# Layer with latent attention, gated linear attention, gated embedding and final norm

A Trainium2 kernel in Tile, and a series of changes to it. Each change is traced through the code, then its result is given.

The kernel runs one layer on 1024 tokens by 1024 features: input projections, a gated linear attention branch (`gla`), a latent attention branch with rotary keys and queries (`make_pair`, `scores`), an output projection, a gated embedding and a final norm. Operands of the large products are split into a high and a low part, and `mm3` accumulates three matmuls per contraction step in PSUM; ScalarE and VectorE evacuate the result into SBUF. Long-lived tiles come from numbered slots that `alloc` takes from a first-in list and `drop` returns, while short-lived ones rotate under the tags `t2` and `g2` and spilled ones go to DRAM scratch such as `d_rq`. Generators such as `stream`, `gla` and `make_pair` interleave independent work in the code. The framework derives the waits from each tile's reads and writes, and `add_manual_dep` adds issue order where accumulation groups share a PSUM bank.

## The inputs

The reference program's inputs, by name, type and shape:

~~~text
x: float32 [1, 1024, 1024]
p: float32 [1, 1, 1024, 256]
positions: int32 [1, 1024]
norm_in_g: float32 [1, 1024]
w_in: float32 [1, 1024, 4784]
q_norm_g: float32 [1, 384]
w_uq: float32 [1, 384, 768]
kv_norm_g: float32 [1, 256]
w_ukv: float32 [1, 256, 1024]
w_gk_up: float32 [1, 16, 256]
b_gk: float32 [1, 256]
gla_norm_g: float32 [1, 128]
w_mla_br: float32 [1, 512, 1024]
w_gla_br: float32 [1, 512, 1024]
w_out: float32 [1, 1024, 1024]
w_ple: float32 [1, 256, 1024]
ple_norm_g: float32 [1, 1024]
ple_gate_norm_g: float32 [1, 1024]
w_ple_gate: float32 [1, 1024, 1024]
final_norm_g: float32 [1024]
~~~

## The kernel

This version passes the check below. Parts that the changes do not touch are left out, as marked.

~~~python
import math
import numpy as np
import concourse.bass as bass
import concourse.tile as tile
from concourse import mybir
F32 = mybir.dt.float32
F32R = mybir.dt.float32r
I32 = mybir.dt.int32
AF = mybir.ActivationFunctionType
ALU = mybir.AluOpType
PSUM = bass.MemoryType.PSUM
DRAM = bass.MemoryType.DRAM
P = 128
S = 1024
D = 1024
HALF = 512
EPS = 1e-6
HEADS = 8
SCALE = (64 + 32) ** -0.5
NSLOT = 35
NMORE = 4
NTMP = 6
NG = 6
V_IN, V_Q, V_KV, V_BGK, V_GLA, V_PLE, V_PG, V_FIN = 0, 8, 11, 13, 15, 16, 24, 32
NVEC = 40
C_ID, C_GM, C_CM, C_RST, C_FREQ, C_SGN = 0, 128, 256, 1280, 1792, 1793
NCST = 1795
MAGIC = 12582912.0
TWO_PI = 2.0 * math.pi
def _pieces(v):
    a = np.float64(v)
    out = []
    for _ in range(2):
        m, e = math.frexp(a)
        p = math.ldexp(round(math.ldexp(m, 12)), e - 12)
        out.append(p)
        a = a - p
    out.append(float(np.float32(a)))
    return out
def hybrid_kernel(tc, a, out):
    nc = tc.nc
    from contextlib import ExitStack
    with ExitStack() as ctx:
        sp = ctx.enter_context(tc.tile_pool(name="slots", bufs=1))
        cp = ctx.enter_context(tc.tile_pool(name="cst", bufs=1))
        tp = ctx.enter_context(tc.tile_pool(name="tmp", bufs=NTMP))
        sm = ctx.enter_context(tc.tile_pool(name="small", bufs=4))
        dr = ctx.enter_context(tc.tile_pool(name="scratch", bufs=1, space=DRAM))
        free = list(range(NSLOT))
        held = {}
        pools = [sp, None]
        count = [0]
        def uid(name):
            count[0] += 1
            return f"{name}_{count[0]}"
        def alloc(dt=F32, name="t"):
            i = free.pop(0)
            t = pools[i >= NSLOT].tile([P, S], dt, tag=f"s{i}", name=uid(name))
            held[id(t)] = (i, t)
            return t
        def drop(*ts):
            for t in ts:
                if id(t) in held:
                    i, _ = held.pop(id(t))
                    free.append(i)
        def big(dt, name):
            return sp.tile([P, 8 * S], dt, tag="big", name=name)
        def t2(name, dt=F32):
            return tp.tile([P, HALF], dt, tag="t2", name=uid(name))
        def small(name, w, dt=F32, bufs=4):
            return sm.tile([P, w], dt, tag=f"{name}{w}", name=uid(name), bufs=bufs)
        def f(t):
            return t.bitcast(F32)
        def hs(h):
            return slice(h * HALF, (h + 1) * HALF)
        ident = cp.tile([P, P], F32, name="ident")
        ones = cp.tile([P, P], F32, name="ones")
        wm0 = cp.tile([P, NVEC + 128], F32, name="wm0")
        vec = wm0[:, 0:NVEC]
        fs = cp.tile([P, 3], F32, name="fs")
        rx = cp.tile([P, 8], F32, name="rx")
        nc.gpsimd.memset(ones, 1.0)
        ones_r = cp.tile([P, P], F32R, name="ones_r")
        nc.scalar.activation(ones_r, ones, AF.Copy)
        warm = cp.tile([P, 1], F32, name="warm")
        nc.scalar.activation(warm, ones[:, 0:1], AF.Exp)
        def col(c):
            return vec[:, c : c + 1]
        def psum_pool(tags, ps):
            def get(tag, name="ps"):
                w, bufs = tags[tag]
                return ps.tile([P, w], F32, tag=tag, name=uid(name), bufs=bufs)
            return get
        def split(dst_hi, dst_lo, src, eng=None):
            nc.scalar.activation(dst_hi, src, AF.Copy)
            (eng or nc.vector).tensor_tensor(dst_lo, src, f(dst_hi), op=ALU.subtract)
        def split_gain(dst_hi, dst_lo, src, g):
            nc.scalar.activation(dst_hi, src, AF.Copy, scale=g)
            nc.vector.scalar_tensor_tensor(dst_lo, src, g, f(dst_hi), op0=ALU.mult, op1=ALU.subtract)
        def load_w(src, w, eng=None):
            raw = alloc(F32, "wr")
            nc.sync.dma_start(raw[:, :w], src)
            hi = alloc(F32R, "wh")
            lo = hi[:, HALF:S] if w <= HALF else alloc(F32R, "wl")
            split(hi[:, :w], lo[:, :w], raw[:, :w], eng)
            drop(raw)
            return hi, lo
        def mm3(ps, lh, ll, rh, rl, first, last):
            nc.tensor.matmul(ps, lh, rh, start=first, stop=False)
            nc.tensor.matmul(ps, lh, rl, start=False, stop=False)
            nc.tensor.matmul(ps, ll, rh, start=False, stop=last)
        def bank(get, hi, lo, w, c0, kts, xh, xl, h, evict, tag="d"):
            ps = get(tag, "d")
            n = len(kts)
            for i, kt in enumerate(kts):
                c = slice(c0 + kt * w, c0 + kt * w + w)
                mm3(ps[:w], hi[:, c], lo[:, c], xh[kt][:, hs(h)], xl[kt][:, hs(h)], i == 0, i == n - 1)
            evict(h, ps)
        def stream(get, jobs, xh, xl, primed=None, ahead=1, order=None):
            order = order or [(n, h) for n in range(len(jobs)) for h in range(2)]
            ws, todo = {}, list(dict.fromkeys(n for n, _ in order))
            if primed:
                ws[todo.pop(0)] = primed
            def fetch():
                if todo:
                    n = todo.pop(0)
                    ws[n] = load_w(jobs[n][0], jobs[n][1] * jobs[n][2])
            while len(ws) < ahead:
                fetch()
            yield
            left = dict.fromkeys(range(len(jobs)), 2)
            for n, h in order:
                src, w, nk, evict = jobs[n]
                if left[n] == 2:
                    fetch()
                bank(get, *ws[n], w, 0, range(nk), xh, xl, h, evict)
                left[n] -= 1
                if not left[n]:
                    drop(*ws.pop(n))
                yield
# ... lines 141 to 154 left out
        def newton1(dst, s1, s2, n):
            v = small("mv", 1)
            nc.vector.tensor_scalar(v, s1, s2, 0.5 / n, op0=ALU.add, op1=ALU.mult)
            yi = small("my", 1, I32)
            nc.vector.tensor_scalar(yi, v.bitcast(I32), 1, None, op0=ALU.logical_shift_right)
            nc.vector.tensor_scalar(yi, yi, -1, 1593268703 - 2**31, op0=ALU.mult, op1=ALU.add)
            y = yi.bitcast(F32)
            for it in range(3):
                t = small("mt", 1)
                nc.vector.tensor_scalar(t, y, y, v, op0=ALU.mult, op1=ALU.mult)
                o = dst if it == 2 else small("mz", 1)
                nc.vector.tensor_scalar(o, t, 1.5, y, op0=ALU.subtract, op1=ALU.mult)
                y = o
        def rstd_rows(get, tag, acc, n, r):
            pr = get(tag, "ss")
            for tb in range(8):
                nc.tensor.matmul(pr[:, tb : tb + 1], acc[:, tb * P : (tb + 1) * P], ones[:, 0:1], start=True, stop=True)
            newton(r, pr[:, :8], n, 8)
        def rstd_parts(r):
            rh, rl = small("rh", 8, F32R, bufs=2), small("rl", 8, bufs=2)
            nc.scalar.activation(rh, r, AF.Copy)
            nc.vector.tensor_tensor(rl, r, f(rh), op=ALU.subtract)
            return f(rh), rl
        def rstd_bcast(get, tag, parts, h):
            pb = get(tag, "rb")[:, :HALF]
            for i, r in enumerate(parts):
                dg = t2("dg", F32R)
                nc.vector.tensor_tensor(
                    dg.rearrange("p (t c) -> p t c", c=P),
                    ident.unsqueeze(1).to_broadcast([P, 4, P]),
                    r[:, 4 * h : 4 * h + 4].unsqueeze(2).to_broadcast([P, 4, P]),
                    op=ALU.mult,
                )
                nc.tensor.matmul(pb, ones_r, dg, start=i == 0, stop=i == 1)
            return pb
        d_e = [dr.tile([P, S], F32, name=f"d_e{m}") for m in range(8)]
        d_gm = [dr.tile([P, S], F32, name=f"d_gm{m}") for m in range(4)]
        d_ta = [dr.tile([P, S], F32, name=f"d_ta{m}") for m in range(8)]
        d_tb = [dr.tile([P, S], F32, name=f"d_tb{m}") for m in range(8)]
        d_rc = [dr.tile([1, HALF], F32, name=f"d_rc{n}") for n in range(16)]
        d_rq = [[dr.tile([P, S], F32, name=f"d_rq{g}{y}") for y in range(2)] for g in range(2)]
        d_zb = [dr.tile([P, S], F32, name=f"d_zb{m}") for m in range(8)]
        W_GQ, W_GK, W_GG, W_GM, W_MA, W_CQ, W_CKV, W_MB = 0, 2, 4, 8, 12, 20, 23, 25
        def job(i, evict):
            return (a["w_in"][i * P : (i + 1) * P, :], P, 8, evict)
# ... lines 200 to 203 left out
        gk = [gqkv[:, (2 + t) * S : (3 + t) * S] for t in range(2)]
        def vtok(tb):
            return gqkv[:, 4 * S + tb * HALF : 4 * S + (tb + 1) * HALF]
        with tc.tile_pool(name="ps0", bufs=1, space=PSUM) as ps0:
            get = psum_pool({"d": (HALF, 6), "u": (HALF, 2)}, ps0)
            def ev_misc(h, ps):
                nc.vector.tensor_tensor(kr[:, hs(h)], ps, rb[:, hs(h)], op=ALU.mult)
            def ev_q(t):
                def ev(h, ps):
                    nc.vector.scalar_tensor_tensor(gq[t][:, hs(h)], ps, 0.125, rb[:, hs(h)], op0=ALU.mult, op1=ALU.mult)
                return ev
            def ev_k(t):
                def ev(h, ps):
                    nc.vector.tensor_tensor(gk[t][:, hs(h)], ps, rb[:, hs(h)], op=ALU.mult)
                return ev
# ... lines 219 to 308 left out
            def rope_tables():
# ... lines 310 to 325 left out
                nc.vector.tensor_scalar(ang, ang, pi_f, -pi_f, op0=ALU.min, op1=ALU.max)
                nc.scalar.activation(cs[0], ang, AF.Sin, scale=0.5)
                nc.scalar.activation(cs[1], ang, AF.Sin, scale=fs[:, 1:2])
                nc.scalar.activation(kk[32:64], ang[32:64], AF.Sin, scale=fs[32:64, 2:3])
                nc.vector.tensor_tensor(cs[0], cs[0], cs[0], op=ALU.mult)
                yield
                nc.vector.tensor_scalar(cs[0], cs[0], -2.0, 1.0, op0=ALU.mult, op1=ALU.add)
                nc.vector.tensor_tensor(kr[0:32], kr[0:32], cs[0][0:32], op=ALU.mult)
                nc.vector.tensor_tensor(kk[0:32], kr[32:64], kk[32:64], op=ALU.mult)
                yield
                nc.vector.tensor_tensor(kr[0:32], kr[0:32], kk[0:32], op=ALU.add)
                split(krt[0:32], krt[32:64], kr[0:32])
                nc.scalar.activation(krt[64:96], f(krt[0:32]), AF.Copy, scale=0.5)
                nc.scalar.activation(krt[96:128], f(krt[32:64]), AF.Copy, scale=0.5)
                drop(ang, kk, kr)
                yield
            krt = alloc(F32R, "krt")
            rope = rope_tables()
            wv += [load_w(a["w_gv"][:, j * S : (j + 1) * S], S) for j in range(2, 4)]
            for tb in range(8):
                ps = get("d", "gv")
                for kt in range(8):
                    hi, lo = wv[kt // 2]
                    c = slice((kt % 2) * HALF, (kt % 2 + 1) * HALF)
                    xs = slice(tb * P, (tb + 1) * P)
                    mm3(ps, xh[kt][:, xs], xl[kt][:, xs], hi[:, c], lo[:, c], kt == 0, kt == 7)
                nc.scalar.activation(vtok(tb), ps, AF.Copy, scale=rx[:, tb : tb + 1])
                for _ in range(2):
                    next(rope, None)
            for hi, lo in wv:
                drop(hi, lo)
        with tc.tile_pool(name="psG", bufs=1, space=PSUM) as psG:
            gctx = ExitStack()
            gp = gctx.enter_context(tc.tile_pool(name="gtmp", bufs=NG))
            get = psum_pool({"d": (HALF, 3), "L": (S, 2), "u": (HALF, 1)}, psG)
            def g2(name, dt=F32):
                return gp.tile([P, HALF], dt, tag="g2", name=uid(name))
            def state_tile(t):
                return gp.tile([P, P], F32, tag=f"st{t}", name=uid("st"), bufs=6)
            sg = [alloc(F32, f"sg{m}") for m in range(4)]
            def scaled(h, ps):
                z = t2("z")
                nc.vector.tensor_tensor(z, ps, rb[:, hs(h)], op=ALU.mult)
                return z
            def halved(h, ps):
                z = t2("z")
                nc.vector.scalar_tensor_tensor(z, ps, 0.5, rb[:, hs(h)], op0=ALU.mult, op1=ALU.mult)
                return z
            def ev_gg(m):
                def ev(h, ps):
                    z, th = halved(h, ps), t2("th")
                    nc.scalar.activation(th, z, AF.Tanh)
                    nc.vector.scalar_tensor_tensor(sg[m][:, hs(h)], th, 1.0, z, op0=ALU.add, op1=ALU.mult)
                return ev
            def ev_gm(m):
                def ev(h, ps):
                    z, th = halved(h, ps), t2("th")
                    nc.scalar.activation(th, z, AF.Tanh)
                    nc.vector.scalar_tensor_tensor(z, th, 1.0, z, op0=ALU.add, op1=ALU.mult)
                    nc.sync.dma_start(d_gm[m][:, hs(h)], z)
                return ev
            def ev_t(dst):
                def ev(h, ps):
                    z = scaled(h, ps)
                    nc.scalar.activation(z, z, AF.Tanh, scale=0.5)
                    nc.sync.dma_start(dst[:, hs(h)], z)
                return ev
            lat, lat_big = {}, []
            def ev_c(nm, n):
                lat[nm] = ([None] * n, [None])
                def of(j):
                    def ev(h, ps):
                        raw, acc_ = lat[nm]
                        if not lat_big:
                            lat_big.append(big(F32, "latents"))
                        if h == 0:
                            o0 = 0 if nm == "ckv" else 3
                            acc_[0] = lat_big[0][:, o0 * S : (o0 + 1) * S]
                            raw[j] = lat_big[0][:, (o0 + 1 + j) * S : (o0 + 2 + j) * S]
                        x = raw[j][:, hs(h)]
                        nc.vector.tensor_tensor(x, ps, rb[:, hs(h)], op=ALU.mult)
                        if j == 0:
                            nc.scalar.activation(acc_[0][:, hs(h)], x, AF.Square)
                        else:
                            sq = t2("csq")
                            nc.scalar.activation(sq, x, AF.Square)
                            nc.gpsimd.tensor_tensor(acc_[0][:, hs(h)], acc_[0][:, hs(h)], sq, op=ALU.add)
# ... lines 413 to 416 left out
            def gla(t, h):
                q, k, b = gq[t][:, hs(h)], gk[t][:, hs(h)], bt[t][:, hs(h)]
                def level(B):
                    n = HALF // (2 * B)
                    def v(x):
                        return x.rearrange("p (n two b) -> p n two b", two=2, b=B)
# ... lines 423 to 431 left out
                    return r_
                def rows(hd):
                    return slice(64 * hd, 64 * hd + 64)
                def cross(L, lt, rt):
                    for c in range(4):
                        for hd in range(2):
                            cs = slice(c * P, (c + 1) * P)
                            nc.tensor.matmul(
                                L[:, hd * HALF + c * P : hd * HALF + (c + 1) * P],
                                lt[rows(hd), cs],
                                rt[rows(hd), cs],
                                start=True,
                                stop=True,
                            )
# ... lines 446 to 486 left out
                L = get("L", "L16")
# ... lines 488 to 499 left out
                for hd in range(2):
                    for c in range(4):
                        for j in (0, 64):
# ... lines 503 to 510 left out
                            )
                at8 = at.rearrange("p (c n) -> p c n", c=8)
                nc.vector.tensor_tensor(at8, L.rearrange("p (c n) -> p c n", c=8), gm16.unsqueeze(1).to_broadcast([P, 8, P]), op=ALU.mult)
                yield
                def put(L, i):
                    nc.vector.copy_predicated(
                        at8,
                        gci[:, i * P : (i + 1) * P].unsqueeze(1).to_broadcast([P, 8, P]),
                        L.rearrange("p (c n) -> p c n", c=8),
                    )
                for i, B in enumerate((8, 4, 2)):
                    r_ = level(B)
                    L = get("L", f"L{B}")
                    cross(L, r_, r_)
                    put(L, i)
                    yield
                dd, rq, rk = g2("dd"), g2("rq"), g2("rk")
                def v2(x):
                    return x.rearrange("p (n two) -> p n two", two=2)
                d0 = dd[:, 0:256]
                nc.vector.tensor_tensor(d0, v2(b)[:, :, 1], v2(b)[:, :, 0], op=ALU.subtract)
                nc.vector.tensor_scalar(d0, d0, -1280.0, None, op0=ALU.max)
                nc.scalar.activation(dd[:, 256:512], d0, AF.Exp, scale=-1.0 / 16.0)
                nc.scalar.activation(d0, d0, AF.Exp, scale=1.0 / 16.0)
                nc.gpsimd.tensor_copy(v2(rq)[:, :, 0], v2(q)[:, :, 0])
                nc.gpsimd.tensor_copy(v2(rk)[:, :, 0], v2(k)[:, :, 0])
                nc.vector.tensor_tensor(v2(rq)[:, :, 1], v2(q)[:, :, 1], d0, op=ALU.mult)
                nc.vector.tensor_tensor(v2(rk)[:, :, 1], v2(k)[:, :, 1], dd[:, 256:512], op=ALU.mult)
                L = get("L", "L1")
                cross(L, rk, rq)
                put(L, 3)
                yield
                ss = small("gss", 8)
                oss = []
                po = [get("L", "o") for _ in range(2)]
                prev = {}
                for c in range(4):
                    tb = 4 * h + c
                    cs = slice(c * P, (c + 1) * P)
                    st = states[c]
                    for part in range(2 if st is None else 3):
                        for hd in range(2):
                            k2 = hd ^ (part == 1)
                            r, hc = rows(k2), slice(hd * HALF + c * P, hd * HALF + (c + 1) * P)
                            e0 = (2 * t + hd) * P
                            lt, rt = (at[r, hc], vtok(tb)[r, e0 : e0 + P]) if part < 2 else (qe[r, cs], st[r, :])
                            i1 = nc.tensor.matmul(po[k2][:, hc], lt, rt, start=part < 2, stop=part == 2 or st is None or k2 != hd)
                            if (k2, hd) in prev:
                                tc.add_manual_dep(
                                    i1.ins,
                                    prev[k2, hd].ins.name,
                                    mybir.DependencyInfo(mybir.DependencyClass.NoSync, mybir.DependencyReason.DATA),
                                    reason="one group at a time in a bank",
                                )
                            prev[k2, hd] = i1
                for hd in range(2):
                    os_ = g2("os")
                    nc.scalar.activation(os_, po[0][:, hs(hd)], AF.Copy)
                    nc.vector.tensor_tensor(os_, po[1][:, hs(hd)], os_, op=ALU.add)
                    junk = t2("junk")
                    for c in range(4):
                        cs = slice(c * P, (c + 1) * P)
                        nc.scalar.activation(junk[:, cs], os_[:, cs], AF.Square, accum_out=ss[:, hd * 4 + c : hd * 4 + c + 1])
                    oss.append(os_)
                drop(at)
                yield
                rs = small("grs", 8)
                newton(rs, ss, 128, 8)
                yield
                for hd in range(2):
                    m = 2 * t + hd
                    os_ = oss[hd]
                    o4 = os_.rearrange("p (c n) -> p c n", c=4)
                    nc.gpsimd.tensor_tensor(o4, o4, rs[:, hd * 4 : hd * 4 + 4].unsqueeze(2).to_broadcast([P, 4, P]), op=ALU.mult)
                    pt = get("u", "oT")
                    for c in range(4):
                        nc.tensor.transpose(pt[:, c * P : (c + 1) * P], os_[:, c * P : (c + 1) * P], ident)
                    nc.vector.scalar_tensor_tensor(sg[m][:, hs(h)], pt, col(V_GLA), sg[m][:, hs(h)], op0=ALU.mult, op1=ALU.mult)
                yield
# ... lines 590 to 597 left out
            def steps():
                for h in range(2):
                    for t in range(2):
                        yield from gla(t, h)
# ... lines 602 to 608 left out
            pools[1] = ctx.enter_context(tc.tile_pool(name="slots2", bufs=1))
            free.extend(range(NSLOT, NSLOT + NMORE))
            oh, ol = [], []
            for m in range(4):
                oh.append(alloc(F32R, "oh"))
                ol.append(alloc(F32R, "ol"))
                split(oh[m], ol[m], sg[m])
                drop(sg[m])
                next(fill)
            def finish_latent(get, t1_, t2_, nm, nfeat, gcol):
                raw, (acc_,) = lat[nm]
                n = len(raw)
                ch = [alloc(F32R, "ch") for _ in range(n)]
                cl = [alloc(F32R, "cl") for _ in range(n)]
                r = small("rstd", 8)
                rstd_rows(get, t1_, acc_, nfeat, r)
                parts = rstd_parts(r)
                for h in range(2):
                    pb = rstd_bcast(get, t2_, parts, h)
                    for j in range(n):
                        xs = raw[j][:, hs(h)]
                        nc.vector.scalar_tensor_tensor(xs, xs, col(gcol + j), pb, op0=ALU.mult, op1=ALU.mult)
                        split(ch[j][:, hs(h)], cl[j][:, hs(h)], xs)
                return ch, cl
            getB = []
            def ev_yb(m):
                def ev(h, ps):
                    tb_ = t2("tb")
                    nc.sync.dma_start(tb_, d_tb[m][:, hs(h)])
                    nc.vector.scalar_tensor_tensor(tb_, tb_, 1.0, ps, op0=ALU.add, op1=ALU.mult)
                    nc.sync.dma_start(d_zb[m][:, hs(h)], tb_)
                return ev
            yb = stream(lambda *x: getB[0](*x), [(a["w_gla_br"][m * P : (m + 1) * P, :], P, 4, ev_yb(m)) for m in range(8)], oh, ol)
            for n in range(n_left - 5):
                next(fill)
            kvh, kvl = finish_latent(get, "u", "L", "ckv", 256, V_KV)
            next(fill)
            next(fill)
            next(fill)
            next(yb)
            for _ in fill:
                pass
            drop(*xh, *xl, rb)
        with tc.tile_pool(name="psB", bufs=1, space=PSUM) as psB:
            get = psum_pool({"d": (HALF, 4), "S": (HALF, 3), "o": (HALF, 1)}, psB)
            getB.append(get)
            cmask = alloc(F32, "cm")
            nc.sync.dma_start(cmask, a["cst"][:, C_CM : C_CM + S])
            wv_ = load_w(a["w_v"], S)
            for _ in range(2):
                next(yb)
            qh, ql = finish_latent(get, "o", "S", "cq", 384, V_Q)
            for _ in range(4):
                next(yb)
            qk = {}
            def rope_queries(g):
                hi, lo = load_w(a["w_qr"][g * P : (g + 1) * P, :], 384)
                def ev(h, ps):
                    t1, t_ = t2("rt"), t2("rt")
                    nc.vector.tensor_tensor(t1, ps, cs[0][:, hs(h)], op=ALU.mult)
                    nc.vector.tensor_tensor(t_[0:64], ps[64:128], cs[1][64:128, hs(h)], op=ALU.mult)
                    nc.vector.tensor_tensor(t_[64:128], ps[0:64], cs[1][0:64, hs(h)], op=ALU.mult)
                    nc.gpsimd.tensor_tensor(t1, t1, t_, op=ALU.add)
                    rh, rl = t2("rh", F32R), t2("rl", F32R)
                    split(rh, rl, t1)
                    for y, r_ in enumerate((rh, rl)):
                        nc.sync.dma_start(d_rq[g][y][:, hs(h)], f(r_))
                for h in range(2):
                    bank(get, hi, lo, P, 0, range(3), qh, ql, h, ev)
                    yield
                drop(hi, lo)
            def make_pair(pr):
                hi, lo = load_w(a["w_qk"][pr * P : (pr + 1) * P, :], 640)
                yield
                for nm in ("qh", "ql", "kh", "kl"):
                    for hn in (2 * pr, 2 * pr + 1):
                        qk[nm, hn] = alloc(F32R, nm)
                for y, nm in enumerate(("kh", "kl")):
                    nc.sync.dma_start(f(qk[nm, 2 * pr][64:96]), f(krt[32 * y : 32 * y + 32]))
                for y, nm in enumerate(("qh", "ql")):
                    d_ = d_rq[pr // 2][y].rearrange("(s h r) c -> h s r c", s=2, h=4)[2 * pr % 4]
                    for s_ in range(2):
                        nc.sync.dma_start(f(qk[nm, 2 * pr][64 + 16 * s_ : 80 + 16 * s_]), d_[s_])
                def ev(x):
                    def ev_(h, ps):
                        split(qk[x + "h", 2 * pr + 1][:, hs(h)], qk[x + "l", 2 * pr + 1][:, hs(h)], ps)
                    return ev_
                for x, c0, n, xh_, xl_ in (("q", 0, 3, qh, ql), ("k", 384, 2, kvh, kvl)):
                    for h in range(2):
                        bank(get, hi, lo, P, c0, range(n), xh_, xl_, h, ev(x))
                        yield
                    for y in range(2):
                        nm = x + "hl"[y]
                        t0, t1 = f(qk[nm, 2 * pr]), f(qk[nm, 2 * pr + 1])
                        nc.sync.dma_start(t0[0:64], t1[0:64])
                        for r in (0, 32):
                            if x == "k":
                                nc.sync.dma_start(t1[r : r + 32], f(krt[64 + 32 * y : 96 + 32 * y]))
                            else:
                                d_ = d_rq[pr // 2][y].rearrange("(s h r) c -> h s r c", s=2, h=4)[2 * pr % 4 + 1]
                                for s_ in range(2):
                                    nc.sync.dma_start(t1[r + 16 * s_ : r + 16 * s_ + 16], d_[s_])
                drop(hi, lo)
            vp = big(F32R, "vp")
            for tb in range(8):
                ps = get("d", "v")
                hi, lo = wv_
                for kt in range(2):
                    c = slice(kt * HALF, (kt + 1) * HALF)
                    xs = slice(tb * P, (tb + 1) * P)
                    mm3(ps, kvh[kt][:, xs], kvl[kt][:, xs], hi[:, c], lo[:, c], kt == 0, kt == 1)
                v4 = vp[:, tb * S : (tb + 1) * S].rearrange("p (n two e) -> p n two e", two=2, e=64)
                split(v4[:, :, 0, :], v4[:, :, 1, :], ps.rearrange("p (n e) -> p n e", e=64))
            drop(*wv_)
            for _ in rope_queries(0):
# ... lines 724 to 727 left out
            def scores(hn, hf, res):
                if hf:
                    sl = [alloc(F32, "p") for _ in range(4)]
                    views = sl
                else:
                    sl = [alloc(F32, "p") for _ in range(2)]
                    views = [sl[0][:, 896:1024], sl[1][:, 0:256], sl[0][:, 512:896], sl[0][:, 0:512]]
                den4 = small("den", 4)
                qh_, ql_, kh_, kl_ = (qk[n, hn][0 : 128 if hn % 2 else 96] for n in ("qh", "ql", "kh", "kl"))
                for qb in range(4 * hf, 4 * hf + 4):
                    w = (qb + 1) * P
                    qs = slice(qb * P, (qb + 1) * P)
                    den = den4[:, qb - 4 * hf : qb - 4 * hf + 1]
                    pt = views[qb - 4 * hf]
                    nm = 3.0e38
                    for c0 in range(0, w, HALF):
                        c = slice(c0, min(w, c0 + HALF))
# ... lines 745 to 782 left out
                def product(kb, n0, ts_):
                    vv = vp[:, kb * S + hn * P : kb * S + (hn + 1) * P]
                    nc.tensor.matmul(po[:, n0:], vv, ts_[:, n0:HALF], start=kb == 0, stop=False)
                    nc.tensor.matmul(po[:, n0:], vv, ts_[:, HALF + n0 : S], start=False, stop=kb == nk - 1)
                    drop(ts_)
# ... lines 788 to 811 left out
            def ev_ya(m):
                def ev(h, ps):
                    if h == 0:
                        mh.append(alloc(F32R, "mh"))
                        ml.append(alloc(F32R, "ml"))
                    ta, zb = t2("ta"), t2("zb")
                    nc.sync.dma_start(ta, d_ta[m][:, hs(h)])
                    nc.sync.dma_start(zb, d_zb[m][:, hs(h)])
                    nc.vector.scalar_tensor_tensor(ta, ta, 1.0, ps, op0=ALU.add, op1=ALU.mult)
                    nc.vector.tensor_tensor(ta, ta, zb, op=ALU.add)
                    split(mh[m][:, hs(h)], ml[m][:, hs(h)], ta)
                return ev
# ... lines 824 to 826 left out
            ya = stream(lambda *x: getC[-1](*x), jobs, ooh, ool, None, 2, order)
            def parts(pr, h):
                if len(ooh) == pr:
                    ooh.append(alloc(F32R, "oh"))
                    ool.append(alloc(F32R, "ol"))
                split(ooh[pr][:, hs(h)], ool[pr][:, hs(h)], og[pr][:, hs(h)])
                if h:
                    drop(og[pr])
            re_ = cp.tile([P, 8], F32, name="re")
# ... lines 836 to 864 left out
            def pump():
                if side and next(side[0], 0) == 0:
                    if side.pop(0) is yb:
                        drop(*oh, *ol)
# ... lines 869 to 920 left out
        with tc.tile_pool(name="psC", bufs=1, space=PSUM) as psC:
            get = psum_pool({"d": (HALF, 5), "t": (HALF, 3)}, psC)
            getC.append(get)
            for n, _ in enumerate(ya):
                if n == 11 - n_pre:
                    w_first = load_w(a["w_out"][0:P, :], S)
            drop(*ooh, *ool)
            gh, gl = [], []
            x2 = big(F32, "x2")
            x2m = x2.rearrange("p (t c) -> p t c", t=8)
            def ev_x2(m):
                def ev(h, ps):
                    if h == 0:
                        gh.append(alloc(F32R, "gh"))
                        gl.append(alloc(F32R, "gl"))
                    xs = t2("xr")
                    nc.sync.dma_start(xs, a["xT"][m * P : (m + 1) * P, hs(h)])
                    nc.vector.scalar_tensor_tensor(xs, ps, 0.5, xs, op0=ALU.mult, op1=ALU.add)
                    split_gain(gh[m][:, hs(h)], gl[m][:, hs(h)], xs, col(V_PG + m))
                    late.append((m, h, xs))
                return ev
            def turn():
                m, h, xs = late.pop(0)
                pt = get("t", "xt")
                for j in range(4):
                    nc.tensor.transpose(pt[:, j * P : (j + 1) * P], xs[:, j * P : (j + 1) * P], ident)
                nc.scalar.activation(x2m[:, 4 * h : 4 * h + 4, m * P : (m + 1) * P], pt.rearrange("p (t c) -> p t c", t=4), AF.Copy)
            late = []
            def load_pg(b):
                src, n = (a["w_pgA"][b * P : (b + 1) * P], 2) if b < 2 else (a["w_pgB"], 4)
                return [load_w(src[:, j * S : (j + 1) * S], S) for j in range(n)]
            wpg = [None] * 3
            jobs = [(a["w_out"][m * P : (m + 1) * P, :], P, 8, ev_x2(m)) for m in range(8)]
            for n, _ in enumerate(stream(get, jobs, mh, ml, w_first)):
                if n == 15:
                    wpg[0] = load_pg(0)
                if n > 1:
                    turn()
            turn()
            drop(*mh, *ml)
            fg = alloc(F32, "fg")
            nc.sync.dma_start(fg, a["fin_g"].to_broadcast([P, S]))
            r2 = []
            dn = cp.tile([P, 1], F32, name="dn")
            nc.gpsimd.memset(dn, D * EPS)
            for tb in range(8):
                s1, r = small("x2s", 1), small("x2r", 1, bufs=8)
                sq = alloc(F32, "sq")
                nc.scalar.activation(sq, x2m[:, tb, :], AF.Square, accum_out=s1)
                drop(sq)
                newton1(r, s1, dn, D)
                nc.vector.tensor_scalar(r, r, 0.5, None, op0=ALU.mult)
                r2.append(r)
            s3 = cp.tile([P, 32], F32, name="s3")
            QW = 256
            def block(tb, b, c0, w, et):
                bw, per = (QW, 4) if b < 2 else (HALF, 2)
                o = b * QW + c0
                ps = get("d", "pg")
                for kt in range(8):
                    hi, lo = wpg[b][kt // per]
                    c = slice((kt % per) * bw + c0, (kt % per) * bw + c0 + w)
                    xs = slice(tb * P, (tb + 1) * P)
                    mm3(ps[:, :w], gh[kt][:, xs], gl[kt][:, xs], hi[:, c], lo[:, c], kt == 0, kt == 7)
                g_ = t2("g")[:, :w]
                nc.scalar.activation(g_, ps[:, :w], AF.Tanh, scale=r2[tb])
                nc.vector.scalar_tensor_tensor(et, g_, 1.0, et, op0=ALU.add, op1=ALU.mult)
                xq = x2m[:, tb, o : o + w]
                nc.vector.scalar_tensor_tensor(xq, et, re_[:, tb : tb + 1], xq, op0=ALU.mult, op1=ALU.add)
                k = tb * 4 + b + (c0 > 0)
                nc.scalar.activation(g_, xq, AF.Square, accum_out=s3[:, k : k + 1])
            for b in range(2):
                wpg[b + 1] = load_pg(b + 1)
                for tb in range(8):
                    et = t2("et")[:, :QW]
                    nc.sync.dma_start(et, d_e[tb][:, b * QW : (b + 1) * QW])
                    block(tb, b, 0, QW, et)
                for w_ in wpg[b]:
                    drop(*w_)
            ets = []
            for tb in range(8):
                ets.append(alloc(F32, "et"))
                nc.sync.dma_start(ets[tb][:, :HALF], d_e[tb][:, HALF:S])
            for tb in range(8):
                cut = HALF if tb < 7 else 256
                k0, n = tb * 4, 2 + (tb == 7)
                if tb == 7:
                    block(tb, 2, 0, cut, ets[tb][:, 0:cut])
                s1, r = small("fs", 1), small("fr", 1)
                nc.vector.tensor_reduce(s1, s3[:, k0 : k0 + n], axis=mybir.AxisListType.X, op=ALU.add)
                nc.vector.tensor_scalar(s1, s1, D * EPS, None, op0=ALU.add)
                c0 = cut % HALF
                block(tb, 2, c0, HALF - c0, ets[tb][:, c0:HALF])
                newton1(r, s3[:, k0 + n : k0 + n + 1], s1, D)
                for h in range(2):
                    xo = x2m[:, tb, hs(h)]
                    nc.gpsimd.tensor_tensor(xo, xo, fg[:, hs(h)], op=ALU.mult)
                    if h:
                        nc.scalar.activation(xo, xo, AF.Copy, scale=r)
                    else:
                        nc.vector.tensor_scalar(xo, xo, r, None, op0=ALU.mult)
                    nc.sync.dma_start(out[tb * P : (tb + 1) * P, hs(h)], xo)
def _tiles(w, cols, width=P):
    K = w.shape[0]
    n = len(cols) // width
    w = w[:, np.asarray(cols)].reshape(K // P, P, n, width)
    return np.ascontiguousarray(w.transpose(2, 1, 0, 3).reshape(n * P, K // P * width))
def _constants():
    c = np.zeros((P, NCST), np.float32)
    c[:, C_ID : C_ID + P] = np.eye(P, dtype=np.float32)
    j, i = np.arange(P)[:, None], np.arange(P)[None, :]
    def lvl(B):
        return (j // (2 * B) == i // (2 * B)) & (j % (2 * B) < B) & (i % (2 * B) >= B)
    c[:, C_GM : C_GM + P] = lvl(64) | lvl(32) | lvl(16)
    c[:, C_CM + S - P : C_CM + S] = np.where(i <= j, 0.0, -3.0e38)
    c[:, C_RST : C_RST + HALF] = (np.arange(HALF) % P != 0).astype(np.float32)[None, :]
    r = 32
    inv = (np.float32(1.0) / (np.float32(10000.0) ** (np.arange(0, r, 2, dtype=np.float32) / np.float32(r)))).astype(np.float32)
    rows = np.arange(P)
    c[:, C_FREQ] = inv[rows % 16]
    c[:, C_SGN] = np.where(rows < 64, 1.0, -1.0)
    c[:, C_SGN + 1] = np.where(rows % 32 < 16, -1.0, 1.0)
    m = np.zeros((P, 4 * P), np.int32)
    for n, B in enumerate((8, 4, 2)):
        m[:, n * P : (n + 1) * P] = lvl(B)
    m[:, 3 * P :] = (j // 2 == i // 2) & (i >= j)
    return c, m
def _layout(inputs):
    g = {k: np.asarray(v) for k, v in inputs.items()}
    o = {}
    o["xT"] = np.ascontiguousarray(g["x"][0].T)
    o["pT"] = np.ascontiguousarray(g["p"][0, 0].T)
    o["positions"] = np.ascontiguousarray(g["positions"])
    w = g["w_in"][0]
    offs = np.concatenate([[0], np.cumsum([384, 256, 32, 512, 256, 256, 512, 16, 512, 1024, 1024])])
    seg = [np.arange(offs[n], offs[n + 1]) for n in range(11)]
    cq, ckv, kr, gm, gq, gk, gv, gl, gg, ma, mb = seg
    krs = np.concatenate([kr[16:], kr[:16]])
    w_misc = _tiles(w, np.concatenate([kr, krs, gl, gl, gl, gl]))
    o["w_in"] = _tiles(w, np.concatenate([gq, gk, gg, gm, ma, cq, ckv, mb]))
    o["w_gv"] = _tiles(w, gv, 512)
    wq, wkv = g["w_uq"][0], g["w_ukv"][0]
    parts = []
    for pr in range(4):
        A, B = 2 * pr, 2 * pr + 1
        n = np.concatenate([np.arange(h * 96, h * 96 + 64) for h in (A, B)])
        kn = np.concatenate([np.arange(h * 128, h * 128 + 64) for h in (A, B)])
        parts.append(np.concatenate([_tiles(wq, n), _tiles(wkv, kn)], axis=1))
    o["w_qk"] = np.ascontiguousarray(np.concatenate(parts, axis=0))
    rows = [np.arange(h * 96 + 64 + s, h * 96 + 80 + s) for g4 in (0, 4) for s in (0, 16) for h in range(g4, g4 + 4)]
    o["w_qr"] = _tiles(wq, np.concatenate(rows))
    o["w_v"] = _tiles(wkv, np.concatenate([np.arange(h * 128 + 64, h * 128 + 128) for h in range(HEADS)]), 512)
    full = np.arange(D)
    o["w_mla_br"] = _tiles(g["w_mla_br"][0], full)
    o["w_gla_br"] = _tiles(g["w_gla_br"][0], full)
    o["w_out"] = _tiles(g["w_out"][0], full)
    o["w_ple"] = np.ascontiguousarray(g["w_ple"][0])
    o["w_pgA"] = _tiles(g["w_ple_gate"][0], full[:512], 256)
    o["w_pgB"] = _tiles(g["w_ple_gate"][0], full[512:], 512)
    o["ple_g"] = np.ascontiguousarray(g["ple_norm_g"]).reshape(1, D)
    o["fin_g"] = np.ascontiguousarray(g["final_norm_g"]).reshape(1, D)
    o["w_gk_up"] = np.ascontiguousarray(np.tile(g["w_gk_up"][0], (4, 1)))
    vecs = [g["norm_in_g"][0], g["q_norm_g"][0], g["kv_norm_g"][0], g["b_gk"][0], g["gla_norm_g"][0], g["ple_norm_g"][0], g["ple_gate_norm_g"][0], g["final_norm_g"]]
    vec = np.concatenate([v.reshape(-1, P) for v in vecs], axis=0).T
    o["w_misc"] = np.ascontiguousarray(np.concatenate([vec, w_misc], axis=1))
    o["cst"], o["cmask"] = _constants()
    return o
def kernel(**inputs):
    import concourse.bacc as bacc
    from concourse.bass_utils import run_bass_kernel_spmd
    nc = bacc.Bacc("TRN2", target_bir_lowering=False, num_devices=1)
    arrays = _layout(inputs)
    aps = {
        n: nc.dram_tensor(f"in_{n}", v.shape, mybir.dt.from_np(v.dtype), kind="ExternalInput").ap() for n, v in arrays.items()
    }
    out = nc.dram_tensor("out_0", (S, D), F32, kind="ExternalOutput").ap()
    with tile.TileContext(nc, schedule_with_timeline_sim=True, auto_bufs=True) as tc:
        hybrid_kernel(tc, aps, out)
    res = run_bass_kernel_spmd(nc, [{f"in_{n}": v for n, v in arrays.items()}], core_ids=[0])
    got = res.results[0]["out_0"]
    return np.asarray(got).reshape(1, S, D)
~~~

## The check

Each version is built for the chip and then run in the instruction-level simulator with its race detector on. The run must end, and the outputs must be finite and agree with the reference within bounds. A version can fail by a data race (a PSUM bank conflict among them), a semaphore race, a deadlock, NaN or inf, wrong values, a read of memory that it has not written, or a refusal by the build. The simulator fills memory that was never written with NaN and refuses most reads of bytes that still belong to an earlier tile. Tile gives a tile its slot at its first write; tiles of one tag take their slots in the order in which the code first writes them, while other ready work may be reordered; a deadlock over slots is found when the kernel is built.

## Change 1, to the kernel above

~~~diff
--- before.py
+++ after.py
@@ -683,15 +683,19 @@
                 for nm in ("qh", "ql", "kh", "kl"):
                     for hn in (2 * pr, 2 * pr + 1):
                         qk[nm, hn] = alloc(F32R, nm)
-                for y, nm in enumerate(("kh", "kl")):
-                    nc.sync.dma_start(f(qk[nm, 2 * pr][64:96]), f(krt[32 * y : 32 * y + 32]))
-                for y, nm in enumerate(("qh", "ql")):
-                    d_ = d_rq[pr // 2][y].rearrange("(s h r) c -> h s r c", s=2, h=4)[2 * pr % 4]
-                    for s_ in range(2):
-                        nc.sync.dma_start(f(qk[nm, 2 * pr][64 + 16 * s_ : 80 + 16 * s_]), d_[s_])
+                for y in range(2):
+                    r = 32 * (2 * pr % 4)
+                    d_ = d_rq[pr // 2][y]
+                    for x, t0, t1 in (("q", d_[r : r + 32], d_[r + 32 : r + 64]), ("k", f(krt[32 * y : 32 * y + 32]), f(krt[64 + 32 * y : 96 + 32 * y]))):
+                        nm = x + "hl"[y]
+                        nc.sync.dma_start(f(qk[nm, 2 * pr][64:96]), t0)
+                        for i in (0, 32):
+                            nc.sync.dma_start(f(qk[nm, 2 * pr + 1][i : i + 32]), t1)
                 def ev(x):
                     def ev_(h, ps):
-                        split(qk[x + "h", 2 * pr + 1][:, hs(h)], qk[x + "l", 2 * pr + 1][:, hs(h)], ps)
+                        for y in range(2):
+                            r = slice(64 * y, 64 * y + 64)
+                            split(qk[x + "h", 2 * pr + y][r, hs(h)], qk[x + "l", 2 * pr + y][r, hs(h)], ps[r])
                     return ev_
                 for x, c0, n, xh_, xl_ in (("q", 0, 3, qh, ql), ("k", 384, 2, kvh, kvl)):
                     for h in range(2):
~~~

In make_pair, the rotary rows of queries and keys are now loaded into both heads' qk tiles before the products, and ev splits each half of ps straight into its own head's tile. Two things are to be checked: whether the slices of d_rq that make_pair reads match the row order rope_queries stores, and whether rows 0:64 of qk[nm, 2 * pr] hold that head's product when scores reads them.

`rope_queries` stores with `nc.sync.dma_start(d_rq[g][y][:, hs(h)], f(r_))`, row for row. `_layout` builds `w_qr` with `s` outside `h`, so rows from 64s + 16h hold half s of head h in the group. For `pr` = 0, `d_[r : r + 32]` is rows 0 to 31, half 0 of heads 0 and 1. Head 0's halves lie in rows 0 to 15 and 64 to 79, so rows 80:96 of `qk["qh", 0]` receive the wrong head's values.

`ev` writes rows 0:64 of the even tile and rows 64:128 of the odd one. The closing loop is still there, and after the `bank` calls it issues `nc.sync.dma_start(t0[0:64], t1[0:64])`. At that point rows 0:64 of `t1` hold the 32 rows that the opening loads put there twice. The copy follows `ev` in the code and replaces the even head's 64 product rows.

The misordered rows are loaded first and the overwrite comes later. Neither stops the run. `scores` contracts rows 0:96 for even heads, so their scores are wrong.

Verdict: it gives wrong values.

Result: the version gave wrong values.

~~~text
output 0 (1, 1024, 1024): relative error 2.855e-01 (under 2e-2 is asked for); farthest at (0, 1013, 871): 18.88138198852539 for -8.227398872375488
~~~

## Change 2, to the kernel above

~~~diff
--- before.py
+++ after.py
@@ -18,7 +18,7 @@
 HEADS = 8
 SCALE = (64 + 32) ** -0.5
 NSLOT = 35
-NMORE = 4
+NMORE = 8
 NTMP = 6
 NG = 6
 V_IN, V_Q, V_KV, V_BGK, V_GLA, V_PLE, V_PG, V_FIN = 0, 8, 11, 13, 15, 16, 24, 32
@@ -672,7 +672,9 @@
                     rh, rl = t2("rh", F32R), t2("rl", F32R)
                     split(rh, rl, t1)
                     for y, r_ in enumerate((rh, rl)):
-                        nc.sync.dma_start(d_rq[g][y][:, hs(h)], f(r_))
+                        d_ = d_rq[g][y].rearrange("(h s r) c -> s h r c", s=2, h=4)
+                        for s_ in range(2):
+                            nc.sync.dma_start(d_[s_][:, :, hs(h)], f(r_[64 * s_ : 64 * s_ + 64]))
                 for h in range(2):
                     bank(get, hi, lo, P, 0, range(3), qh, ql, h, ev)
                     yield
@@ -697,17 +699,6 @@
                     for h in range(2):
                         bank(get, hi, lo, P, c0, range(n), xh_, xl_, h, ev(x))
                         yield
-                    for y in range(2):
-                        nm = x + "hl"[y]
-                        t0, t1 = f(qk[nm, 2 * pr]), f(qk[nm, 2 * pr + 1])
-                        nc.sync.dma_start(t0[0:64], t1[0:64])
-                        for r in (0, 32):
-                            if x == "k":
-                                nc.sync.dma_start(t1[r : r + 32], f(krt[64 + 32 * y : 96 + 32 * y]))
-                            else:
-                                d_ = d_rq[pr // 2][y].rearrange("(s h r) c -> h s r c", s=2, h=4)[2 * pr % 4 + 1]
-                                for s_ in range(2):
-                                    nc.sync.dma_start(t1[r + 16 * s_ : r + 16 * s_ + 16], d_[s_])
                 drop(hi, lo)
             vp = big(F32R, "vp")
             for tb in range(8):
@@ -947,9 +938,8 @@
                 nc.scalar.activation(x2m[:, 4 * h : 4 * h + 4, m * P : (m + 1) * P], pt.rearrange("p (t c) -> p t c", t=4), AF.Copy)
             late = []
             def load_pg(b):
-                src, n = (a["w_pgA"][b * P : (b + 1) * P], 2) if b < 2 else (a["w_pgB"], 4)
-                return [load_w(src[:, j * S : (j + 1) * S], S) for j in range(n)]
-            wpg = [None] * 3
+                return [load_w(a["w_pg"][b * P : (b + 1) * P, j * S : (j + 1) * S], S) for j in range(4)]
+            wpg = [None] * 2
             jobs = [(a["w_out"][m * P : (m + 1) * P, :], P, 8, ev_x2(m)) for m in range(8)]
             for n, _ in enumerate(stream(get, jobs, mh, ml, w_first)):
                 if n == 15:
@@ -972,14 +962,12 @@
                 nc.vector.tensor_scalar(r, r, 0.5, None, op0=ALU.mult)
                 r2.append(r)
             s3 = cp.tile([P, 32], F32, name="s3")
-            QW = 256
             def block(tb, b, c0, w, et):
-                bw, per = (QW, 4) if b < 2 else (HALF, 2)
-                o = b * QW + c0
+                o = b * HALF + c0
                 ps = get("d", "pg")
                 for kt in range(8):
-                    hi, lo = wpg[b][kt // per]
-                    c = slice((kt % per) * bw + c0, (kt % per) * bw + c0 + w)
+                    hi, lo = wpg[b][kt // 2]
+                    c = slice((kt % 2) * HALF + c0, (kt % 2) * HALF + c0 + w)
                     xs = slice(tb * P, (tb + 1) * P)
                     mm3(ps[:, :w], gh[kt][:, xs], gl[kt][:, xs], hi[:, c], lo[:, c], kt == 0, kt == 7)
                 g_ = t2("g")[:, :w]
@@ -989,28 +977,27 @@
                 nc.vector.scalar_tensor_tensor(xq, et, re_[:, tb : tb + 1], xq, op0=ALU.mult, op1=ALU.add)
                 k = tb * 4 + b + (c0 > 0)
                 nc.scalar.activation(g_, xq, AF.Square, accum_out=s3[:, k : k + 1])
-            for b in range(2):
-                wpg[b + 1] = load_pg(b + 1)
-                for tb in range(8):
-                    et = t2("et")[:, :QW]
-                    nc.sync.dma_start(et, d_e[tb][:, b * QW : (b + 1) * QW])
-                    block(tb, b, 0, QW, et)
-                for w_ in wpg[b]:
-                    drop(*w_)
+            wpg[1] = load_pg(1)
+            for tb in range(8):
+                et = t2("et")
+                nc.sync.dma_start(et, d_e[tb][:, 0:HALF])
+                block(tb, 0, 0, HALF, et)
+            for w_ in wpg[0]:
+                drop(*w_)
             ets = []
             for tb in range(8):
                 ets.append(alloc(F32, "et"))
                 nc.sync.dma_start(ets[tb][:, :HALF], d_e[tb][:, HALF:S])
             for tb in range(8):
                 cut = HALF if tb < 7 else 256
-                k0, n = tb * 4, 2 + (tb == 7)
+                k0, n = tb * 4, 1 + (tb == 7)
                 if tb == 7:
-                    block(tb, 2, 0, cut, ets[tb][:, 0:cut])
+                    block(tb, 1, 0, cut, ets[tb][:, 0:cut])
                 s1, r = small("fs", 1), small("fr", 1)
                 nc.vector.tensor_reduce(s1, s3[:, k0 : k0 + n], axis=mybir.AxisListType.X, op=ALU.add)
                 nc.vector.tensor_scalar(s1, s1, D * EPS, None, op0=ALU.add)
                 c0 = cut % HALF
-                block(tb, 2, c0, HALF - c0, ets[tb][:, c0:HALF])
+                block(tb, 1, c0, HALF - c0, ets[tb][:, c0:HALF])
                 newton1(r, s3[:, k0 + n : k0 + n + 1], s1, D)
                 for h in range(2):
                     xo = x2m[:, tb, hs(h)]
@@ -1075,8 +1062,7 @@
     o["w_gla_br"] = _tiles(g["w_gla_br"][0], full)
     o["w_out"] = _tiles(g["w_out"][0], full)
     o["w_ple"] = np.ascontiguousarray(g["w_ple"][0])
-    o["w_pgA"] = _tiles(g["w_ple_gate"][0], full[:512], 256)
-    o["w_pgB"] = _tiles(g["w_ple_gate"][0], full[512:], 512)
+    o["w_pg"] = _tiles(g["w_ple_gate"][0], full, 512)
     o["ple_g"] = np.ascontiguousarray(g["ple_norm_g"]).reshape(1, D)
     o["fin_g"] = np.ascontiguousarray(g["final_norm_g"]).reshape(1, D)
     o["w_gk_up"] = np.ascontiguousarray(np.tile(g["w_gk_up"][0], (4, 1)))
@@ -1088,7 +1074,7 @@
 def kernel(**inputs):
     import concourse.bacc as bacc
     from concourse.bass_utils import run_bass_kernel_spmd
-    nc = bacc.Bacc("TRN2", target_bir_lowering=False, num_devices=1)
+    nc = bacc.Bacc("TRN2", target_bir_lowering=False, num_devices=1, dynamic_dma_scratch_size=1024)
     arrays = _layout(inputs)
     aps = {
         n: nc.dram_tensor(f"in_{n}", v.shape, mybir.dt.from_np(v.dtype), kind="ExternalInput").ap() for n, v in arrays.items()
~~~

The change stores d_rq head by head, drops make_pair's closing copies, merges the ple-gate weights into w_pg with two 512-column blocks, raises NMORE, and sets dynamic_dma_scratch_size. Two things are to be checked: whether rows 0:64 of both heads' qk tiles receive what scores reads there, and whether make_pair reads d_rq in the row order that rope_queries writes.

`ev` is not in the diff: its `split` writes all 128 rows of `qk[x + "h", 2 * pr + 1]` and its low part, and nothing of the even tiles. The even tiles keep only the loads into `64:96` for keys and `64 + 16 * s_ : 80 + 16 * s_` for queries. The line that filled their rows 0:64, `nc.sync.dma_start(t0[0:64], t1[0:64])`, is deleted.

For an even `hn`, `scores` reads rows `0 : 96`. `alloc` hands out slots that `drop` returned, so rows 0:64 of `qk["qh", 2 * pr]` are still an earlier tile's bytes, and the read is refused. In the odd tile rows 0:64 keep the even head's product where rotary rows belong.

The store now puts half s of head h at row 32h + 16s, while `make_pair` still views `d_rq` as `"(s h r) c -> h s r c"`, row 64s + 16h. For head 0, half 1 it fetches rows 64:80, which hold head 2, half 0. That fault only alters values; the refused read in `scores` ends the run before any output is compared.

Verdict: it reads memory that it has not written, or goes out of bounds.

Result: the version read memory that it had not written, or went out of bounds.

~~~text
RuntimeError: Attempt to read data for sbuf tensor qh_607_4161 (id: 470) accessed memory that's potentially conflicting with
  - xl7_35_212 (line 58, 
~~~

## Change 3, to the kernel above

~~~diff
--- before.py
+++ after.py
@@ -357,7 +357,7 @@
         with tc.tile_pool(name="psG", bufs=1, space=PSUM) as psG:
             gctx = ExitStack()
             gp = gctx.enter_context(tc.tile_pool(name="gtmp", bufs=NG))
-            get = psum_pool({"d": (HALF, 3), "L": (S, 2), "u": (HALF, 1)}, psG)
+            get = psum_pool({"d": (HALF, 2), "L": (S, 2), "o": (HALF, 1), "u": (HALF, 1)}, psG)
             def g2(name, dt=F32):
                 return gp.tile([P, HALF], dt, tag="g2", name=uid(name))
             def state_tile(t):
@@ -542,31 +542,33 @@
                 yield
                 ss = small("gss", 8)
                 oss = []
-                po = [get("L", "o") for _ in range(2)]
-                prev = {}
-                for c in range(4):
-                    tb = 4 * h + c
-                    cs = slice(c * P, (c + 1) * P)
-                    st = states[c]
-                    for part in range(2 if st is None else 3):
-                        for hd in range(2):
-                            k2 = hd ^ (part == 1)
-                            r, hc = rows(k2), slice(hd * HALF + c * P, hd * HALF + (c + 1) * P)
-                            e0 = (2 * t + hd) * P
-                            lt, rt = (at[r, hc], vtok(tb)[r, e0 : e0 + P]) if part < 2 else (qe[r, cs], st[r, :])
-                            i1 = nc.tensor.matmul(po[k2][:, hc], lt, rt, start=part < 2, stop=part == 2 or st is None or k2 != hd)
-                            if (k2, hd) in prev:
-                                tc.add_manual_dep(
-                                    i1.ins,
-                                    prev[k2, hd].ins.name,
-                                    mybir.DependencyInfo(mybir.DependencyClass.NoSync, mybir.DependencyReason.DATA),
-                                    reason="one group at a time in a bank",
-                                )
-                            prev[k2, hd] = i1
+                prev = None
                 for hd in range(2):
+                    po = get("o", "o")
+                    e0 = (2 * t + hd) * P
+                    for c in range(4):
+                        tb = 4 * h + c
+                        cs = slice(c * P, (c + 1) * P)
+                        st = states[c]
+                        i1 = nc.tensor.matmul(
+                            po[:, cs],
+                            at[:, hd * HALF + c * P : hd * HALF + (c + 1) * P],
+                            vtok(tb)[:, e0 : e0 + P],
+                            start=True,
+                            stop=st is None,
+                        )
+                        if c:
+                            tc.add_manual_dep(
+                                i1.ins,
+                                prev.ins.name,
+                                mybir.DependencyInfo(mybir.DependencyClass.NoSync, mybir.DependencyReason.DATA),
+                                reason="one group at a time in a bank",
+                            )
+                        prev = i1
+                        if st is not None:
+                            prev = nc.tensor.matmul(po[:, cs], qe[rows(hd), cs], st[rows(hd), :], start=False, stop=True)
                     os_ = g2("os")
-                    nc.scalar.activation(os_, po[0][:, hs(hd)], AF.Copy)
-                    nc.vector.tensor_tensor(os_, po[1][:, hs(hd)], os_, op=ALU.add)
+                    nc.scalar.activation(os_, po, AF.Copy)
                     junk = t2("junk")
                     for c in range(4):
                         cs = slice(c * P, (c + 1) * P)
@@ -641,7 +643,7 @@
             yb = stream(lambda *x: getB[0](*x), [(a["w_gla_br"][m * P : (m + 1) * P, :], P, 4, ev_yb(m)) for m in range(8)], oh, ol)
             for n in range(n_left - 5):
                 next(fill)
-            kvh, kvl = finish_latent(get, "u", "L", "ckv", 256, V_KV)
+            kvh, kvl = finish_latent(get, "o", "L", "ckv", 256, V_KV)
             next(fill)
             next(fill)
             next(fill)
~~~

The output product in gla now contracts all 128 rows of at per matmul into one single-bank po per head under a new tag "o", taking one buffer from "d"; finish_latent's first call uses "o". Two things are to be checked: whether each start=True matmul in po follows the preceding group's last matmul, and whether the single "o" slot is released before each next tile's first write.

Per `c`, the loop issues a `start=True` matmul over all 128 rows of `at` and, where `st` exists, a `start=False` one from `rows(hd)` into the same bytes. `po` is 512 fp32 columns, one bank, so the four groups share its clear. `prev` ends as the group's last matmul, and from `c` = 1 `add_manual_dep` puts the next start behind it. The Trainium skill's page "PSUM — Partial Sum Buffer" states that matmuls start and complete in program order, so every clear falls between groups. Each `po` sees only one 64-row position, `rows(hd)`.

The tags need 2 + 4 + 1 + 1 = 8 banks of 8. The sole reader of `po`, `nc.scalar.activation(os_, po, AF.Copy)`, stands before the next `get("o", "o")`. Its `g2` slot can come from `dd`, `rq` or `rk`, whose last readers precede the product. In `finish_latent`, `rstd_rows` follows the last such copy, and `newton` takes `pr[:, :8]`, eight written columns. With two buffers `d` still suffices, since `bank` evicts its tile in the same call. Both places hold.

Verdict: it passes the check.

Result: the version passed the check.

## Change 4, to the kernel above

~~~diff
--- before.py
+++ after.py
@@ -542,31 +542,33 @@
                 yield
                 ss = small("gss", 8)
                 oss = []
-                po = [get("L", "o") for _ in range(2)]
-                prev = {}
+                po = get("L", "o")
+                prev = [None, None]
                 for c in range(4):
                     tb = 4 * h + c
                     cs = slice(c * P, (c + 1) * P)
                     st = states[c]
                     for part in range(2 if st is None else 3):
                         for hd in range(2):
-                            k2 = hd ^ (part == 1)
-                            r, hc = rows(k2), slice(hd * HALF + c * P, hd * HALF + (c + 1) * P)
+                            o = po[:, hd * HALF + c * P : hd * HALF + (c + 1) * P]
                             e0 = (2 * t + hd) * P
-                            lt, rt = (at[r, hc], vtok(tb)[r, e0 : e0 + P]) if part < 2 else (qe[r, cs], st[r, :])
-                            i1 = nc.tensor.matmul(po[k2][:, hc], lt, rt, start=part < 2, stop=part == 2 or st is None or k2 != hd)
-                            if (k2, hd) in prev:
+                            r = rows(hd ^ (part == 1))
+                            if part < 2:
+                                lt, rt = at[r, hd * HALF + c * P : hd * HALF + (c + 1) * P], vtok(tb)[r, e0 : e0 + P]
+                            else:
+                                lt, rt = qe[r, cs], st[r, :]
+                            i1 = nc.tensor.matmul(o, lt, rt, start=part == 0, stop=part == (1 if st is None else 2))
+                            if prev[hd]:
                                 tc.add_manual_dep(
                                     i1.ins,
-                                    prev[k2, hd].ins.name,
+                                    prev[hd].ins.name,
                                     mybir.DependencyInfo(mybir.DependencyClass.NoSync, mybir.DependencyReason.DATA),
                                     reason="one group at a time in a bank",
                                 )
-                            prev[k2, hd] = i1
+                            prev[hd] = i1
                 for hd in range(2):
                     os_ = g2("os")
-                    nc.scalar.activation(os_, po[0][:, hs(hd)], AF.Copy)
-                    nc.vector.tensor_tensor(os_, po[1][:, hs(hd)], os_, op=ALU.add)
+                    nc.scalar.activation(os_, po[:, hs(hd)], AF.Copy)
                     junk = t2("junk")
                     for c in range(4):
                         cs = slice(c * P, (c + 1) * P)
~~~

In gla, the matmuls from both row halves of at and the state matmul now accumulate into one po region per head, replacing two po tiles that were added afterwards. Two things are to be checked: whether matmuls from different row halves may write the same bank of po in this sequence, and whether the start flags and prev[hd] chain keep each group's partial sums until its last matmul.

`po` is one `L` tile of 1024 fp32 columns, two banks, with head 0 in the first and head 1 in the second. For `c` = 0 the matmuls come in this order: part 0 of head 0 from `rows(0)`, part 0 of head 1 from `rows(1)`, part 1 of head 0 from `rows(1)`. The first and the third have stationary operands at partitions 0 and 64, two row tiles of the 64-row mode, and both write the same 128 columns of head 0's bank on all partitions.

The manual link between them is a `NoSync` edge, which fixes issue order and adds no semaphore wait. The Trainium skill's page "PSUM — Partial Sum Buffer" states that writes from different row tiles of one mode into one bank and quadrant collide, with an error from 4 columns up. Nothing keeps these two apart.

`start=part == 0` gives one clear per group, and `prev[hd]` issues the next chunk's start behind the last part. The flags lose no partial sum in issue order. The collision arises inside the first group already, so the sequence is a race.

Verdict: it fails with a data race.

Result: the version failed with a data race.

~~~text
PsumBankConflict: PSUM bank conflict (core 0): PE WRITE(o_186_1345) and the earlier PE WRITE(o_186_1345) both use PSUM bank 0, partitions 0-31, and nothing orders them: the earlier instruction is PE instruction #745 and engine PE is only synchronized with PE instructions through #720. PSUM collision: two Tensor Engine matmuls from different row tiles (stationary operands at SBUF partitions 0 and 64, tiling mode 64x128) write the same PSUM bank quadrant (partitions 0-127 and 0-127) without ordering. The PE array runs different row tiles of one tiling mode concurrently; on trn2 this is NRT error 1004 (PSUM_COLLISION) at 4 or more fp32 columns per matmul and silently wrong sums at 1-2 columns. Order the two with a semaphore wait, or put them on different banks. (neuron-cc's scheduler fences such pairs, in a pass concourse does not run; Tile serializes the accesses to each PSUM bank.)
[cut]
~~~

## Change 5, on top of change 3

~~~diff
--- before.py
+++ after.py
@@ -674,7 +674,9 @@
                     rh, rl = t2("rh", F32R), t2("rl", F32R)
                     split(rh, rl, t1)
                     for y, r_ in enumerate((rh, rl)):
-                        nc.sync.dma_start(d_rq[g][y][:, hs(h)], f(r_))
+                        d_ = d_rq[g][y].rearrange("(h s r) c -> s h r c", s=2, h=4)
+                        for s_ in range(2):
+                            nc.sync.dma_start(d_[s_][:, :, hs(h)], f(r_[64 * s_ : 64 * s_ + 64]))
                 for h in range(2):
                     bank(get, hi, lo, P, 0, range(3), qh, ql, h, ev)
                     yield
@@ -685,15 +687,19 @@
                 for nm in ("qh", "ql", "kh", "kl"):
                     for hn in (2 * pr, 2 * pr + 1):
                         qk[nm, hn] = alloc(F32R, nm)
-                for y, nm in enumerate(("kh", "kl")):
-                    nc.sync.dma_start(f(qk[nm, 2 * pr][64:96]), f(krt[32 * y : 32 * y + 32]))
-                for y, nm in enumerate(("qh", "ql")):
-                    d_ = d_rq[pr // 2][y].rearrange("(s h r) c -> h s r c", s=2, h=4)[2 * pr % 4]
-                    for s_ in range(2):
-                        nc.sync.dma_start(f(qk[nm, 2 * pr][64 + 16 * s_ : 80 + 16 * s_]), d_[s_])
+                for y in range(2):
+                    r = 32 * (2 * pr % 4)
+                    d_ = d_rq[pr // 2][y]
+                    for x, t0, t1 in (("q", d_[r : r + 32], d_[r + 32 : r + 64]), ("k", f(krt[32 * y : 32 * y + 32]), f(krt[64 + 32 * y : 96 + 32 * y]))):
+                        nm = x + "hl"[y]
+                        nc.sync.dma_start(f(qk[nm, 2 * pr][64:96]), t0)
+                        for i in (0, 32):
+                            nc.sync.dma_start(f(qk[nm, 2 * pr + 1][i : i + 32]), t1)
                 def ev(x):
                     def ev_(h, ps):
-                        split(qk[x + "h", 2 * pr + 1][:, hs(h)], qk[x + "l", 2 * pr + 1][:, hs(h)], ps)
+                        for y in range(2):
+                            r = slice(64 * y, 64 * y + 64)
+                            split(qk[x + "h", 2 * pr + y][r, hs(h)], qk[x + "l", 2 * pr + y][r, hs(h)], ps[r])
                     return ev_
                 for x, c0, n, xh_, xl_ in (("q", 0, 3, qh, ql), ("k", 384, 2, kvh, kvl)):
                     for h in range(2):
~~~

rope_queries now stores d_rq head by head; make_pair loads rotary rows into both heads' qk tiles before the products, and ev splits each half of ps into its own head's tile. Two things are to be checked: whether every read of d_rq in make_pair matches the stored row order, and whether rows 0:64 of qk[nm, 2 * pr] keep ev's result until scores reads them.

The new store puts half s of head h at row 32h + 16s of `d_rq`. The opening loads of `make_pair` agree with it: `r = 32 * (2 * pr % 4)`, the even head in `d_[r : r + 32]`, the odd one in the next 32 rows. The closing loop, however, still reads through `"(s h r) c -> h s r c"` at `2 * pr % 4 + 1`. For `pr` = 0 that is rows 16:32 and 80:96, which now hold half 1 of head 0 and half 1 of head 2. They replace rows 0:64 of the odd query tiles.

`ev` writes rows 0:64 of the even tile, and of the odd tile only rows 64:128. `nc.sync.dma_start(t0[0:64], t1[0:64])` comes after it in the code and copies the odd head's 32 rotary rows, held twice, over the even head's 64 product rows, for queries and keys.

Within each closing trip for the queries this copy precedes the misordered reread, so the lost product is met first. Neither stops the run: `scores` contracts rows 0:96 of even heads and 0:128 of odd ones, and both give wrong scores.

Verdict: it gives wrong values.

Result: the version gave wrong values.

~~~text
output 0 (1, 1024, 1024): relative error 3.496e-01 (under 2e-2 is asked for); farthest at (0, 575, 288): -6.262598514556885 for 20.104671478271484
~~~
